# A change to a kernel

A Trainium2 kernel in Tile. Each change is traced through the code before it is run; then its result is given, and at the end why.

## The inputs

From the reference program:

~~~python
D_MODEL = 1024
BATCH = 1
SEQ = 512
DEPTH = 1
DEC_BATCH = 1
DEC_SEQ = 1024
PAST_LEN = 128
GRID_W = 64
HEAD_DIM = 64
RMS_EPS = 1e-6
NEG_INF = -1e30
NA_HEADS = 8
NA_WIN_ROWS = 8
NA_WIN_COLS = 16
NA_COL_BLOCK = 16
NA_KEY_COLS = NA_COL_BLOCK + NA_WIN_COLS
DIFF_HEADS = 4
DIFF_Q_BLOCK = 128
DIL_PAIRS = ((128, 1), (512, 4), (2048, 16))
DIL_GROUPS = 3
DIL_HEADS = 4
DIL_Q_BLOCK = 64
A_W = NA_HEADS * HEAD_DIM
B_QK = DIFF_HEADS * 2 * HEAD_DIM
B_W = DIFF_HEADS * 2 * HEAD_DIM
C_QKV = DIL_GROUPS * DIL_HEADS * HEAD_DIM
C_W = DIL_HEADS * HEAD_DIM
N_BRANCH = 3
IN_SPLITS = (A_W, A_W, A_W, A_W, B_QK, B_QK, B_W, B_W, C_QKV, C_QKV, C_QKV, C_W, N_BRANCH * D_MODEL)
IN_WIDTH = 4 * A_W + 2 * B_QK + 2 * B_W + 3 * C_QKV + C_W + N_BRANCH * D_MODEL
kernel_name = 'hybrid_natten_diff_dilated_encoder'
_drawn_inputs = setup_inputs
def setup_inputs(seed: int = 0) -> dict:
    key = jax.random.key(seed)
    ks = jax.random.split(key, 13)
    f32 = jnp.float32
    nrm = lambda k_, shape: jax.random.normal(k_, shape, dtype=f32)
    return {
        'x_prompt': nrm(ks[0], (BATCH, SEQ, D_MODEL)),
        'x_sample': nrm(ks[1], (DEC_BATCH, DEC_SEQ, D_MODEL)),
        'g_norm': 1.0 + 0.05 * nrm(ks[2], (DEPTH, D_MODEL)),
        'w_in': nrm(ks[3], (DEPTH, D_MODEL, IN_WIDTH)) * D_MODEL ** -0.5,
        'b_gate': 0.1 * nrm(ks[4], (DEPTH, N_BRANCH, D_MODEL)),
        'rpb': 0.1 * nrm(ks[5], (DEPTH, NA_HEADS, 2 * NA_WIN_ROWS - 1, 2 * NA_WIN_COLS - 1)),
        'lam_qk': 0.1 * nrm(ks[6], (DEPTH, 4, HEAD_DIM)),
        'g_diff': 1.0 + 0.05 * nrm(ks[7], (DEPTH, 2 * HEAD_DIM)),
        'w_br_a': nrm(ks[8], (DEPTH, A_W, D_MODEL)) * A_W ** -0.5,
        'w_br_b': nrm(ks[9], (DEPTH, B_W, D_MODEL)) * B_W ** -0.5,
        'w_br_c': nrm(ks[10], (DEPTH, C_W, D_MODEL)) * C_W ** -0.5,
        'w_out': nrm(ks[11], (DEPTH, D_MODEL, D_MODEL)) * D_MODEL ** -0.5,
        'g_final': 1.0 + 0.05 * nrm(ks[12], (D_MODEL,)),
    }
def setup_inputs(seed=0):
    import zlib
    import numpy as np
    out = dict(_drawn_inputs(seed))
    spreads = {}
    factors = {'b_gate': 5.637, 'rpb': 8.0, 'g_diff': 4.317}
    for name, (base, spread) in spreads.items():
        noise = np.random.default_rng([zlib.crc32(name.encode()), seed]).standard_normal(out[name].shape)
        drawn = base * np.exp(spread * noise) if base else spread * noise
        out[name] = __import__('jax').numpy.asarray(drawn.astype(out[name].dtype))
    for name, factor in factors.items():
        out[name] = (out[name] * factor).astype(out[name].dtype)
    return out
~~~

## The kernel

This version passes the check below. Parts that the changes do not touch are left out, as marked.

~~~python
from contextlib import ExitStack
import numpy as np
import concourse.bass as bass
import concourse.tile as tile
from concourse import mybir
F32 = mybir.dt.float32
F32R = mybir.dt.float32r
BF16 = mybir.dt.bfloat16
AF = mybir.ActivationFunctionType
OP = mybir.AluOpType
PSUM = bass.MemoryType.PSUM
DRAM = bass.MemoryType.DRAM
BIG = 1e30
EPS = 1e-6
D = 1024
INW = 9728
NTOK = 1536
QA, KA, VA, ZA = 0, 512, 1024, 1536
QB, KB, VB, ZB = 2048, 2560, 3072, 3584
QC, KC, VC, ZC, GL = 4096, 4864, 5632, 6400, 6656
SLOPE_B = [2.0 ** (-2 * (h + 1)) for h in range(4)]
KSTART = (0, 8, 24, 32)
# ... lines 23 to 27 left out
    def band(rel, ok, slope, dil):
        t = -slope * (dil * np.abs(rel)).astype(np.float32)
        return np.where(ok, t, np.float32(-BIG)).astype(np.float32) * np.float32(8)
# ... lines 31 to 53 left out
def rows(a, off, dims):
    return bass.AP(tensor=a.tensor, offset=a.offset + off, ap=[list(d) for d in dims])
class Buf:
    def __init__(self, prog, tag, shape, dtype, name):
        self.prog, self.tag, self.shape, self.dtype, self.name = prog, tag, list(shape), dtype, name
        self.free = int(np.prod(shape[1:]))
        self.seq = self.slot = self.real = None
        self.left = 0
        self.acc, self.last = [], []
class View:
    def __init__(self, buf, ap, chain=()):
        self.buf, self.ap, self.chain = buf, ap, chain
    def _next(self, ap, step):
        return View(self.buf, ap, self.chain + (step,))
    def __getitem__(self, idx):
        return self._next(self.ap[idx], lambda r: r[idx])
    def rearrange(self, pat, **kw):
        return self._next(self.ap.rearrange(pat, **kw), lambda r: r.rearrange(pat, **kw))
    def bitcast(self, dt):
        return self._next(self.ap, lambda r: r.bitcast(dt))
    def rows(self, off, dims):
        return self._next(rows(self.ap, off, dims), lambda r: rows(r[:], off, dims))
    def real(self):
        r = self.buf.real
        for f in self.chain:
            r = f(r)
        return r if self.chain else r[:]
    def size(self):
        n = 1
        for _, k in self.ap.ap[1:]:
            n *= k
        return n
    def box(self):
        off, dims = self.ap.offset, [list(d) for d in self.ap.ap]
        if self.buf.tag in ("dram",):
            return 0, 1, off, off + sum(s * (n - 1) for s, n in dims) + 1
        f = self.buf.free
        p0, f0 = off // f, off % f
        return p0, p0 + dims[0][1], f0, f0 + sum(s * (n - 1) for s, n in dims[1:]) + 1
def overlap(a, b):
    return a[0] < b[1] and b[0] < a[1] and a[2] < b[3] and b[2] < a[3]
def inside(a, b):
    return b[0] <= a[0] and a[1] <= b[1] and b[2] <= a[2] and a[3] <= b[3]
# ... lines 97 to 100 left out
    def __init__(self, prog, name, real):
        self.prog, self.name, self.real = prog, name, real
    def __getattr__(self, meth):
        def call(*args, **kw):
            self.prog.record(self, meth, args, kw)
        return call
class Program:
# ... lines 108 to 125 left out
    def template(self, shape, dtype):
        key = (tuple(shape), str(dtype))
        if key not in self.templates:
            self.templates[key] = self.scratch.dram_tensor(f"t{len(self.templates)}", list(shape), dtype,
                                                           kind="Internal").ap()
        return self.templates[key]
    def tile(self, tag, shape, dtype, name=None):
        b = Buf(self, tag, shape, dtype, name or tag)
        if tag in self.nseq:
            b.seq = self.nseq[tag]
            self.nseq[tag] += 1
        else:
            self.statics.append(b)
        return View(b, self.template(shape, dtype))
    def any(self, *ways):
        op = self.record(*ways[0])
        op.ways = [(e.name, m, ar, k, self.price(e.name, m, ar, k)) for e, m, ar, k in ways]
# ... lines 143 to 188 left out
    def operands(self, args, kw):
        outs = [kw["out"]] if "out" in kw else [args[0]]
        if kw.get("accum_out") is not None:
            outs.append(kw["accum_out"])
        ins = [x for x in list(args) + list(kw.values()) if isinstance(x, View) and all(x is not o for o in outs)]
        return outs, ins
    def price(self, eng, meth, args, kw):
# ... lines 196 to 212 left out
        if eng == "ACT":
            src = args[1].buf.tag in PSUM_TAGS
            return n * 0.000833 + (0.051 if src else 0.094) + 0.093 * (len(views) - 2), LAT, 0
        if eng == "DVE":
            psum = any(v.buf.tag in PSUM_TAGS for v in views)
# ... lines 218 to 227 left out
    def order(self):
# ... lines 229 to 240 left out
        def offer(o):
            if len(o.ways) == 1:
                load[o.eng] += o.cost
            for w in o.ways:
                heapq.heappush(ready[w[0]], (o.prio, o.idx, o))
# ... lines 246 to 250 left out
        def can(o):
# ... lines 252 to 257 left out
            for t, seqs in tags.items():
                if sorted(seqs) != list(range(nxt[t], nxt[t] + len(seqs))) or used[t] + len(seqs) > self.caps[t][1]:
                    return False
            for c, n in classes.items():
# ... lines 262 to 267 left out
        def way(o, e):
            return next(w for w in o.ways if w[0] == e)
        def better(o, e):
            mine = now + load[e] + way(o, e)[4][0]
            return any(w[0] != e and max(busy[w[0]], now) + load[w[0]] + w[4][0] < mine - eps for w in o.ways)
# ... lines 273 to 347 left out
    def emit(self, pools, static_pool, dram_pool):
        order = self.order()
        for b in self.statics:
            p = dram_pool if b.tag == "dram" else static_pool
            b.real = p.tile(b.shape, b.dtype, name=b.name, tag=f"{b.name}_{id(b)}")
        engs = {"SP": self.nc.sync, "ACT": self.nc.scalar, "DVE": self.nc.vector, "POOL": self.nc.gpsimd,
                "PE": self.nc.tensor}
        def val(x):
            return x.real() if isinstance(x, View) else x
        for o in order:
            for b in o.first:
# ... lines 359 to 361 left out
                b.real = pools[c][b.slot].tile(b.shape, b.dtype, tag=c, name=b.name)
            IDS.append((self.nc.next_id(), o))
            getattr(engs[o.eng], o.meth)(*[val(x) for x in o.args], **{k: val(x) for k, x in o.kw.items()})
LAT = 0.3
AHEAD = 600
SE = ["P"] * 4
LE = ["P", "D", "P", "D", "D", "D", "D"]
RESERVE = {"e": 2}
HS_AT = 25
DIRECT = 1
P_AT = list(range(12))
S_AT = [12 + 2 * i for i in range(12)]
SLOTS = {"k9": (2, 9216), "k8": (11, 8192), "k4": (15, 4096), "k2": (18, 2048), "k1": (3, 1024), "b": (8, 2048)}
CAPS = {"tab": ("k9", 2), "x": ("k9", 1), "wo9": ("k9", 1), "ybl": ("k9", 1), "tpl": ("k9", 1),
        "th": ("k8", 10), "v": ("k8", 1), "f": ("k8", 2), "fs": ("k8", 1), "p01": ("k8", 2), "yh": ("k8", 4), "wo8": ("k8", 3),
        "tp": ("k4", 7), "tl": ("k4", 4), "xp": ("k4", 4), "raw": ("k4", 3), "qk": ("k4", 7), "e": ("k4", 3),
        "stg": ("k4", 2), "vp": ("k4", 2), "gf": ("k4", 1), "pre": ("k4", 4), "yl": ("k8", 2), "ych": ("k4", 7),
        "wol": ("k4", 4), "mh": ("k4", 2), "ml": ("k4", 2), "mr": ("k4", 2), "xt": ("k4", 3),
        "tpb": ("k2", 6), "ws": ("k2", 3), "wh": ("k2", 3), "wl": ("k2", 3), "c": ("k2", 5),
        "pt": ("k2", 3), "ft": ("k2", 2), "y": ("k2", 2), "bb": ("k2", 2), "stp": ("k2", 2),
        "ycl": ("k2", 3), "yraw": ("k4", 4), "g": ("k2", 8), "mb": ("k2", 2), "wb": ("k1", 3)}
for _t, (_n, _w) in {"rstd": (2, 1), "ss": (2, 1), "ss2": (3, 2), "st": (4, 4), "cz": (4, 2), "stb": (4, 6),
                     "czb": (4, 4), "ssb": (4, 2), "st2": (2, 32), "s2n": (2, 32), "st1": (2, 32), "cmb": (1, 96),
                     "ff": (1, 32)}.items():
    SLOTS["s_" + _t] = (_n, 4 * _w)
    CAPS[_t] = ("s_" + _t, _n)
PSUM_TAGS = {"p": 2, "s": 3, "t": 2, "o": 1}
for _t, _n in PSUM_TAGS.items():
    CAPS[_t] = ("b", _n)
def build(ctx, tc, a):
    nc = tc.nc
    pg = Program(tc, nc, SLOTS, CAPS)
    act, dve, pool, pe = pg.act, pg.dve, pg.pool, pg.pe
    dma = pg.sync.dma_start
    def static(shape, name):
        return pg.tile("static", shape, F32, name)
    def load(dst, src, off, dims):
        dma(dst, src.rows(off, dims) if isinstance(src, View) else rows(src, off, dims))
    def pt_tile():
        return pg.tile("pt", [128, 512], F32)
    def small(n, tag):
        return pg.tile(tag, [128, n], F32)
    def copy(dst, src, scale=None, engines="AD"):
        ways = []
        if "A" in engines:
            ways.append((act, "activation", (dst, src, AF.Copy), {} if scale is None else {"scale": scale}))
        if "D" in engines and scale is None:
            ways.append((dve, "tensor_copy", (dst, src), {}))
        elif "D" in engines:
            ways.append((dve, "tensor_scalar", (dst, src, scale, None), {"op0": OP.mult}))
        pg.any(*ways)
    def tt(dst, x, y, op, engines="DP"):
        pg.any(*[({"D": dve, "P": pool}[e], "tensor_tensor", (dst, x, y), {"op": op}) for e in engines])
    def split(hi, lo, x, scale=None, psum=False, lo_on="DP"):
        copy(hi, x, scale)
        if scale is None:
            tt(lo, x, hi.bitcast(F32), OP.subtract, "D" if psum else lo_on)
        else:
            dve.scalar_tensor_tensor(lo, x, scale, hi.bitcast(F32), op0=OP.mult, op1=OP.subtract)
    ident = static([128, 128], "ident")
    dma(ident, a["c_ident"])
    mhalf = static([128, 4], "mhalf")
    pool.memset(mhalf, -0.5)
# ... lines 425 to 427 left out
    E = pg.tile("dram", [8, 48, 15, 32], F32, "E")
    YG = [pg.tile("dram", [10, 128, 512], F32, f"YG{i}") for i in range(3)]
    MG = [pg.tile("dram", [8, 128, 512], F32, f"MG{i}") for i in range(3)]
    def preamble():
        load(bg, a["b_gate"], 0, [[1, 128], [1024, 3], [128, 8]])
        load(gd, a["g_diff"], 0, [[1, 128], [1, 1]])
        lq = pg.tile("pre", [128, 4, 64], F32)
        load(lq, a["lam_qk"], 0, [[0, 128], [64, 4], [1, 64]])
        dve.tensor_scalar(bg, bg, 0.5, None, op0=OP.mult)
        dve.tensor_scalar(gd, gd, 0.8, None, op0=OP.mult)
        ls = static([128, 2], "ls")
        lt = pg.tile("pre", [128, 2, 64], F32)
        for i in range(2):
            dve.tensor_tensor_reduce(out=lt[:, i], in0=lq[:, 2 * i], in1=lq[:, 2 * i + 1], scale=1.0,
                                     scalar=0.0, op0=OP.mult, op1=OP.add, accum_out=ls[:, i:i + 1])
        act.activation(ls, ls, AF.Exp)
        dve.scalar_tensor_tensor(neglam, ls[:, 1:2], -0.2, ls[:, 0:1], op0=OP.add, op1=OP.subtract)
        fill = pg.tile("pre", [128, 480], F32)
        pool.memset(fill, -8 * BIG)
        for i in range(3):
            dma(E.rows(480 * i, [[1440, 128], [1, 480]]), fill, group="E")
        rp = pg.tile("pre", [120, 31], F32)
        load(rp, a["rpb"], 0, [[31, 120], [1, 31]])
        dve.tensor_scalar(rp, rp, 8.0, None, op0=OP.mult)
        R8 = pg.tile("dram", [8, 15, 31], F32, "R8")
        dma(R8.rows(0, [[31, 120], [1, 31]]), rp)
        def part(k):
            for ct, c in ((k // 4, 4 * (k % 4) + i) for i in range(4)):
                qc = (0, 16, 48)[ct] + c
                ks = (0, 8, 32)[ct]
                qs = min(max(qc - 8, 0), 48)
                dma(E[:, ct * 16 + c, :, qs - ks:qs - ks + 16],
                    R8[:, :, qs - qc + 15:qs - qc + 31], group="Ew")
        return part
    def rstd(ss):
        r = small(1, "rstd")
        pool.tensor_scalar(r, ss, 1.0 / D, EPS, op0=OP.mult, op1=OP.add)
        pool.tensor_tensor(r, r, mhalf[:, 0:1], op=OP.pow)
        return r
    xs = {"p": rows(a["x_prompt"], 0, [[D, 512], [1, D]]), "s": rows(a["x_sample"], 0, [[D, 1024], [1, D]])}
    def load_gf(src):
        g = pg.tile("gf", [128, D], F32)
        load(g, src, 0, [[0, 128], [1, D]])
        return g
    def hprep(s):
        x = xs[s]
        n = 256 if s == "p" else 512
        gf = load_gf(a["g_norm"])
        T = {}
        if n == 256:
            t12 = pg.tile("tpl", [128, 2, 4, n], F32R)
            lo = {"t1": t12[:, 0], "t2": t12[:, 1]}
        if n == 256:
            T["b01"] = pg.tile("p01", [128, 4, n], F32R), pg.tile("p01", [128, 4, n], BF16)
        for k in ("b00", "b10", "b11", "t2", "t3", "t1", "t4"):
            hi = pg.tile("tp" if n == 256 else "th", [128, 4, n], F32R)
            if k not in ("t1", "t2", "t3"):
                l = pg.tile("tpb" if n == 256 else "tl", [128, 4, n], BF16)
            elif n == 512:
                l = pg.tile("th", [128, 4, n], F32R)
            elif k == "t3":
                l = [pg.tile("tpb", [128, 2, n], F32R) for _ in range(2)]
            else:
                l = lo[k]
            T[k] = hi, l
        yield T
        for t in range(n // 128):
            f = pg.tile("f" if n == 256 else "fs", [128, 4, 4, 128], F32)
            if n == 256:
                x2 = [pg.tile("xp", [128, D], F32) for _ in range(2)]
            else:
                x2 = pg.tile("x", [128, 2, D], F32)
                x2 = [x2[:, 0], x2[:, 1]]
            for c in range(2):
                r0 = n * c + 128 * t
                xc = x2[c]
                dma(xc, x[r0:r0 + 128])
                sq = pg.tile("ft", [128, 512], F32)
                s2 = small(2, "ss2")
                act.activation(sq, xc[:, :512], AF.Square, accum_out=s2[:, 0:1])
                sq = pg.tile("ft", [128, 512], F32)
                dve.tensor_tensor_reduce(out=sq, in0=xc[:, 512:], in1=xc[:, 512:], scale=1.0, scalar=0.0,
                                         op0=OP.mult, op1=OP.add, accum_out=s2[:, 1:2])
                ss = small(1, "ss")
                dve.tensor_tensor(ss, s2[:, 0:1], s2[:, 1:2], op=OP.add)
                r = rstd(ss)
                dve.scalar_tensor_tensor(xc, xc, r, gf, op0=OP.mult, op1=OP.mult)
                for k in range(2):
                    transpose4(f[:, 2 * c + k].rearrange("p k t -> p (k t)"),
                               [xc[:, 512 * k + 128 * i:512 * k + 128 * i + 128] for i in range(4)])
            f00, f10, f01, f11 = (f[:, i] for i in range(4))
            def put(k, src):
                c = slice(128 * t, 128 * t + 128)
                hi, lo = T[k]
                if isinstance(lo, list):
                    for i in range(2):
                        split(hi[:, 2 * i:2 * i + 2, c], lo[i][:, :, c], src[:, 2 * i:2 * i + 2])
                else:
                    split(hi[:, :, c], lo[:, :, c], src)
            yield
            put("b00", f00)
            put("b10", f10)
            put("b11", f11)
            if n == 256:
                put("b01", f01)
            tt(f00, f01, f00, OP.subtract)
            tt(f01, f11, f01, OP.subtract)
            tt(f11, f11, f00, OP.subtract)
            yield
            put("t2", f11)
            put("t3", f01)
            put("t1", f00)
            tt(f10, f11, f10, OP.subtract)
            put("t4", f10)
            yield
    def split_w(raw, lo_on="DP", half=True):
        n = raw.ap.ap[1][1]
        wh = pg.tile("wh", [128, 4, 128], F32R)[:, :n]
        wl = pg.tile("wl", [128, 4, 128], F32R)[:, :n]
        split(wh, wl, raw, lo_on=lo_on)
        ws = [wh, wl, wh]
        if half:
            ws[2] = pg.tile("wb", [128, 4, 128], BF16)[:, :n]
            copy(ws[2], raw)
        return [[w[:, k] for k in range(n)] for w in ws]
    def mm3(ps, w, xh, xl):
        n = len(xh)
        for k in range(n):
            pe.matmul(ps, w[0][k], xh[k], start=k == 0, stop=False)
        for k in range(n):
            pe.matmul(ps, w[1][k], xh[k], start=False, stop=False)
        for k in range(n):
            pe.matmul(ps, w[2][k], xl[k], start=False, stop=k == n - 1)
    def strassen(col, T, n, put, direct):
        raw = []
        for k in range(2):
            r = pg.tile("raw", [128, 4, 256], F32)
            load(r, a["w_in"], col + 512 * k * INW, [[INW, 128], [128 * INW, 4], [1, 256]])
            raw.append(r)
        a0, a1 = (raw[k][:, :, :128] for k in range(2))
        b0, b1 = (raw[k][:, :, 128:] for k in range(2))
        if direct:
            for i, (w0, w1) in enumerate(((a0, a1), (b0, b1))):
                w = [x + y for x, y in zip(split_w(w0), split_w(w1))]
                c = pg.tile("c", [128, 512], F32)
                for j in range(2):
                    ps = pg.tile("p", [128, 512], F32)[:, :n]
                    mm3(ps, w, *[[T[f"b{k // 4}{j}"][x][:, k % 4] for k in range(8)] for x in range(2)])
                    copy(c[:, n * j:n * j + n], ps)
                put(i, 0, c)
            return
        def ws(x, y, op, on):
            s = pg.tile("ws", [128, 4, 128], F32)
            tt(s, x, y, op, on)
            return s
        def mul(x, q, on):
            hi, lo = T[q]
            w = split_w(x, on, q not in ("t1", "t2", "t3"))
            ps = pg.tile("p", [128, 512], F32)[:, :n]
            mm3(ps, w, [hi[:, k] for k in range(4)],
                [lo[k // 2][:, k % 2] if isinstance(lo, list) else lo[:, k] for k in range(4)])
            return ps
        ct, left = {}, [2, 2]
        def out(i, j):
            if n == 512:
                return pg.tile("c", [128, n], F32)
            if i not in ct:
                ct[i] = pg.tile("c", [128, 2, n], F32)
            return ct[i][:, j]
        def done(i, j, c):
            left[i] -= 1
            if n == 512:
                put(i, j, c)
            elif left[i] == 0:
                put(i, 0, ct[i].rearrange("p a b -> p (a b)"))
        s1 = ws(b0, b1, OP.add, SE[0])
        s2 = ws(s1, a0, OP.subtract, SE[1])
        c00 = out(0, 0)
        p = mul(a0, "b00", LE[0])
        copy(c00, p)
        s3 = ws(a0, b0, OP.subtract, SE[2])
        c01 = out(0, 1)
        p = mul(s2, "t2", LE[1])
        tt(c01, p, c00, OP.add, "D")
        s4 = ws(a1, s2, OP.subtract, SE[3])
        p = mul(a1, "b10", LE[2])
        tt(c00, p, c00, OP.add, "D")
        done(0, 0, c00)
        c10 = out(1, 0)
        p = mul(s3, "t3", LE[3])
        tt(c10, p, c01, OP.add, "D")
        c11 = out(1, 1)
        p = mul(s1, "t1", LE[4])
        tt(c11, p, c10, OP.add, "D")
        done(1, 1, c11)
        tt(c01, p, c01, OP.add, "D")
        p = mul(b1, "t4", LE[5])
        tt(c10, c10, p, OP.subtract, "D")
        done(1, 0, c10)
        p = mul(s4, "b11", LE[6])
        tt(c01, p, c01, OP.add, "D")
        done(0, 1, c01)
    U = {s: [pg.tile("dram", [nb, 128, 512], F32, f"U{s}{i}") for i in range(INW // 128)]
         for s, nb in (("p", 1), ("s", 2))}
    def project(s, col, T, direct=False):
        n = 256 if s == "p" else 512
        def put(i, j, c):
            if col >= GL:
                k = (col - GL) // 128 + i
                act.activation(c, c, AF.Tanh, scale=0.5, bias=bg[:, k // 8, k % 8:k % 8 + 1])
            dma(U[s][col // 128 + i][j], c)
        strassen(col, T, n, put, direct)
    def fetch(s, col, L):
        if L == 512:
            t = pg.tile("stp", [128, 512], F32)
            dma(t, U[s][col // 128][0])
        else:
            t = pg.tile("stg", [128, 1024], F32)
            dma(t.rearrange("p (b t) -> p b t", b=2), U[s][col // 128].rearrange("b p t -> p b t"))
        return t
    def nat(t, p0=0, p1=128):
        return t[p0:p1]
    def cls(t, p0=0, p1=128):
        return t[p0:p1].rearrange("p (c j m) -> p c j m", c=4, j=4)
    def src_view(x, view, p0=0, p1=128):
        return x[p0:p1].rearrange("p (m j c) -> p c j m", j=4, c=4) if view is cls else x[p0:p1]
    def pieces(x, view, L):
        if view != "blk":
            return [(lambda t, p0, p1: src_view(t, view, p0, p1), lambda t, p0, p1: view(t, p0, p1))]
        return [(lambda t, p0, p1, s=s: t[p0:p1, s:s + 512].rearrange("p (r b c) -> p b r c", b=4, c=16),
                 lambda t, p0, p1, s=s: t[p0:p1, s:s + 512].rearrange("p (b r c) -> p b r c", b=4, c=16))
                for s in range(0, L, 512)]
    def qk_tiles(n, L, dt=F32R):
        if L == 1024:
            return [pg.tile("qk", [128, 1024], dt) for _ in range(n)]
        out = []
        while len(out) < n:
            t = pg.tile("qk", [128, 2, 512], dt)
            out += [t[:, 0], t[:, 1]]
        return out[:n]
    def q_tiles(x, L, view, scale=None):
        q = qk_tiles(2, L)
        for f, g in pieces(x, view, L):
            for j in range(2):
                s, d = 64 * j, 64 - 64 * j
                split(g(q[j], s, s + 64), g(q[j], d, d + 64), f(x, s, s + 64), scale)
        return q
    def k_tiles(x, L, view):
        kh = qk_tiles(2, L)
        kl = qk_tiles(1, L)[0]
        for j in range(2):
            s, d = 64 * j, 64 - 64 * j
            for f, g in pieces(x, view, L):
                split(g(kh[j], s, s + 64), g(kl, s, s + 64), f(x, s, s + 64))
                copy(g(kh[j], d, d + 64), f(x, s, s + 64))
        return kh, kl
    def v_tile(L):
        return pg.tile("v", [128, 16, 128], F32) if L == 1024 else pg.tile("vp", [128, 8, 128], F32)
    def flat(v):
        return v.rearrange("p a c -> p (a c)")
    def transpose4(dst, srcs):
        ps = pg.tile("t", [128, 512], F32)
        for i, s in enumerate(srcs):
            pe.transpose(ps[:, 128 * i:128 * i + 128], s, ident)
        n = 128 * len(srcs)
        copy(dst, ps[:, :n])
    def z_tile(s, col, b):
        y = pg.tile("y", [128, 512], F32)
        dma(y, U[s][col // 128][b])
        t = pg.tile("ft", [128, 512], F32)
        act.activation(t, y, AF.Tanh, scale=0.5)
        dve.scalar_tensor_tensor(y, t, 1.0, y, op0=OP.add, op1=OP.mult)
        return y
    def e_tile():
        return pg.tile("e", [128, 1024], F32)
    def store_yg(s, b, chunk, y):
        dma(YG[b if s == "p" else 1 + b][chunk], y)
    def qk_scores(pss, q, kh, kl, qv, kv):
        for j in range(2):
            pe.matmul(pss[j], qv(q[j]), kv(kh[j]), start=True, stop=False)
        for j in range(2):
            s = slice(64 * j, 64 * j + 64)
            pe.matmul(pss[j], qv(q[j])[s], kv(kl)[s], start=False, stop=True)
    def transposed(es, n):
        if n <= 256:
            pt = pt_tile()
            transpose4(pt[:, :2 * n], [ej[:, 128 * i:128 * i + 128] for ej in es for i in range(n // 128)])
            return pt[:, :n], pt[:, n:2 * n]
        out = []
        for ej in es:
            out.append(pt_tile())
            transpose4(out[-1][:, :n], [ej[:, 128 * i:128 * i + 128] for i in range(n // 128)])
        return out
    def pv(dst, vs, pts):
        n = len(vs)
        for i in range(n):
            for j in range(2):
                s = slice(64 * j, 64 * j + 64)
                pe.matmul(dst[s], vs[i][:, s], pts[j][i], start=i == 0, stop=i == n - 1)
    def softmax_e(e, ps, bias, scale, st):
        dve.tensor_tensor_reduce(out=e, in0=ps, in1=bias, scale=scale, scalar=3e38,
                                 op0=OP.add, op1=OP.min, accum_out=st[:, 0:1])
        act.activation(e, e, AF.Exp, scale=-1.0, bias=st[:, 0:1], accum_out=st[:, 1:2])
    def mixer_a(sq, u, L):
        nh = L // 512
        nk = 12 if nh == 2 else 8
        n = nk * 32
        c0 = 128 * u
        tb = []
        for j in range(2):
            h = 2 * u + j
            t_ = pg.tile("tab", [128, 2304], F32)
            if nh == 2:
                pool.memset(t_, -8 * BIG)
            t = t_[:, :nh * 3 * nk * 32].rearrange("p (s c k) -> p s c k", s=nh, c=3)
            for s in range(nh):
                for r8 in range(8):
                    r = 8 * s + r8
                    rs = min(max(r - 4, 0), 8 * nh - 8)
                    k0 = rs - 4 * s
                    load(t[16 * r8:16 * r8 + 16, s, :, 32 * k0:32 * k0 + 256], E,
                         h * 48 * 480 + (rs - r + 7) * 32, [[480, 16], [16 * 480, 3], [1, 256]])
            tb.append(t)
        q = q_tiles(fetch(sq, QA + c0, L), L, "blk")
        kh, kl = k_tiles(fetch(sq, KA + c0, L), L, nat)
        v = v_tile(L)
        x = fetch(sq, VA + c0, L)
        for b in range(nh):
            sv = x[:, 512 * b:512 * b + 512].rearrange("p (r c) -> p r c", c=64)
            for g in range(2):
                vt = pg.tile("ft", [128, 512], F32)
                for cb in range(2 * g, 2 * g + 2):
                    copy(vt[:, 256 * (cb % 2):256 * (cb % 2) + 256].rearrange("p (r c) -> p r c", c=32),
                         sv[:, :, KSTART[cb]:KSTART[cb] + 32])
                transpose4(flat(v[:, 8 * b + 4 * g:8 * b + 4 * g + 4]),
                           [vt[:, 128 * i:128 * i + 128] for i in range(4)])
        for s in range(nh):
            o = pg.tile("o", [128, 512], F32)
            y = z_tile(sq, ZA + c0, s)
            for cb in range(4):
                ct = (0, 1, 1, 2)[cb]
                e = e_tile()
                st = small(4, "st")
                cz = small(2, "cz")
                pss = [pg.tile("s", [128, 512], F32)[:, :n] for _ in range(2)]
                qk_scores(pss, q, kh, kl, lambda t: t[:, 512 * s + 128 * cb:512 * s + 128 * cb + 128],
                          lambda t: t.rearrange("p (r c) -> p r c", c=64)[:, 4 * s:4 * s + nk, KSTART[cb]:KSTART[cb] + 32])
                es = [e[:, 512 * j:512 * j + n] for j in range(2)]
                for j in range(2):
                    softmax_e(es[j], pss[j], tb[j][:, s, ct], -0.125, st[:, 2 * j:2 * j + 2])
                    dve.reciprocal(cz[:, j:j + 1], st[:, 2 * j + 1:2 * j + 2])
                    dve.tensor_scalar(es[j], es[j], cz[:, j:j + 1], None, op0=OP.mult)
                pts = transposed(es, n)
                m = nk // 4
                pv(o[:, 128 * cb:128 * cb + 128],
                   [v[:, 8 * ((s + i) // 2) + 2 * cb + (s + i) % 2] for i in range(m)],
                   [[pt[:, 128 * i:128 * i + 128] for i in range(m)] for pt in pts])
            yv = y.rearrange("p (r b c) -> p b r c", b=4, c=16)
            dve.tensor_tensor(yv, o.rearrange("p (b r c) -> p b r c", b=4, c=16), yv, op=OP.mult)
            store_yg(sq, s, u, y)
    dist = {}
    def mixer_b(sq, u, L):
        nh = L // 512
        c0 = 128 * u
        if sq not in dist:
            dist[sq] = pg.tile("tab", [128, 2304], F32)[:, :1920]
            dma(dist[sq], a["c_dist"])
        q = q_tiles(fetch(sq, QB + c0, L), L, nat, 0.125 / SLOPE_B[u])
        kh, kl = k_tiles(fetch(sq, KB + c0, L), L, nat)
# ... lines 797 to 800 left out
        for i in range(L // 128):
# ... lines 802 to 804 left out
            elif i % 2:
                pair = pg.tile("tab", [128, 2, 1024], F32)
# ... lines 807 to 809 left out
            if i % 4 == 0:
                y = z_tile(sq, ZB + c0, i // 4)
            st = small(6, "stb")
            es = []
            for hf in range(nh):
                pss = [pg.tile("s", [128, 512], F32) for _ in range(2)]
# ... lines 816 to 818 left out
                for m in range(2):
                    dve.tensor_tensor_reduce(
                        out=pair[m][:, 512 * hf:512 * hf + 512], in0=pss[m], in1=dist[sq][:, x0:x0 + 512],
                        scale=-SLOPE_B[u], scalar=3e38 if hf == 0 else st[:, m:m + 1],
                        op0=OP.add, op1=OP.min, accum_out=st[:, 2 * hf + m:2 * hf + m + 1])
            for m in range(2):
                e = pair[m]
                nm = st[:, m:m + 1] if nh == 1 else st[:, 2 + m:3 + m]
                act.activation(e[:, :L], e[:, :L], AF.Exp, scale=-1.0, bias=nm, accum_out=st[:, 4 + m:5 + m])
                es.append(e)
            cz = small(4, "czb")
            dve.reciprocal(cz[:, 0:2], st[:, 4:6])
            dve.scalar_tensor_tensor(cz[:, 2:3], st[:, 4:5], cz[:, 1:2], neglam, op0=OP.mult, op1=OP.mult)
            w = es[0]
            dve.scalar_tensor_tensor(w[:, :L], es[1][:, :L], cz[:, 2:3], w[:, :L], op0=OP.mult, op1=OP.add)
            o = pg.tile("o", [128, 512], F32)
# ... lines 835 to 840 left out
            on = pt_tile()
            ss = small(2, "ssb")
            act.activation(on[:, :128], o[:, :128], AF.Copy)
            act.activation(on[:, 128:256], on[:, :128], AF.Square, scale=cz[:, 0:1], accum_out=ss[:, 0:1])
            pool.tensor_scalar(ss[:, 1:2], ss[:, 0:1], 1.0 / 128, EPS, op0=OP.mult, op1=OP.add)
            pool.tensor_tensor(ss[:, 1:2], ss[:, 1:2], mhalf[:, 0:1], op=OP.pow)
            pool.tensor_tensor(ss[:, 0:1], ss[:, 1:2], cz[:, 0:1], op=OP.mult)
            dve.tensor_scalar(on[:, :128], on[:, :128], ss[:, 0:1], None, op0=OP.mult)
            ot = pg.tile("t", [128, 512], F32)
            pe.transpose(ot[:, :128], on[:, :128], ident)
            c = 128 * (i % 4)
            dve.scalar_tensor_tensor(y[:, c:c + 128], ot[:, :128], gd, y[:, c:c + 128], op0=OP.mult, op1=OP.mult)
            if i % 4 == 3:
                store_yg(sq, i // 4, 4 + u, y)
    def dilated(sq, u, L):
        g1 = 128 * u + 256
        g2 = 128 * u + 512
        T = L // 128
        n4 = L // 4
        nch = n4 // 128
        t2 = pg.tile("tab", [128, 2304], F32)[:, :2 * (T // 4) * (n4 + 128)].rearrange("p (j s k) -> p j s k", j=2, s=T // 4)
        for j in range(2):
            dma(t2[:, j] if T == 8 else t2[:, j, 0], a["c_cs" if T == 8 else "c_cp"][2 * u + j])
        v = v_tile(L)
        for gi, g in enumerate((g1, g2)):
            x = fetch(sq, VC + g, L)
            vt = qk_tiles(1, L, F32)[0]
            copy(cls(vt), src_view(x, cls))
            for t4 in range(T // 4):
                transpose4(flat(v[:, T * gi + 4 * t4:T * gi + 4 * t4 + 4]),
                           [vt[:, 512 * t4 + 128 * i:512 * t4 + 128 * i + 128] for i in range(4)])
        q4 = q_tiles(fetch(sq, QC + g1, L), L, cls)
        kh, kl = k_tiles(fetch(sq, KC + g1, L), L, cls)
        qk16 = pg.tile("tab" if L == 1024 else "qk", [128, 2, L], F32)
# ... lines 875 to 877 left out
        O2 = qk_tiles(1, L, F32)[0]
        st = small(32, "st2")
        for t in range(T):
            c, hf = t // nch, t % nch
            if t % 4 == 0:
                o = pg.tile("o", [128, 512], F32)
            e = e_tile()
            pss = [pg.tile("s", [128, 512], F32) for _ in range(2)]
# ... lines 886 to 892 left out
            for j in range(2):
                k = 4 * t + 2 * j
                softmax_e(es[j], pss[j][:, :n], t2[:, j, hf], -0.125, st[:, k:k + 2])
            pts = transposed(es, n)
            pv(o[:, 128 * (t % 4):128 * (t % 4) + 128], [v[:, c * nch + i] for i in range(nch)] + [v[:, T + t]],
               [[pt[:, 128 * i:128 * i + 128] for i in range(nch + 1)] for pt in pts])
            if t % 4 == 3:
                m = L // 16
                nc_ = 512 // n4
                c0 = (t // 4) * nc_
                act.activation(O2[:, :L].rearrange("p (m j c) -> p c j m", j=4, c=4)[:, c0:c0 + nc_],
                               o.rearrange("p (c j m) -> p c j m", c=nc_, j=4), AF.Copy)
        S2 = pg.tile("dram", [1024, 4], F32, "S2")
        span = L // 16
        sv = st[:, :4 * T].rearrange("p (c h f) -> p c h f", c=4, f=4)
        for j in range(4):
            p0, hf = (span * j) % 128, (span * j) // 128
            dma(S2.rows(16 * j, [[64, span], [4, 4], [1, 4]]), sv[p0:p0 + span, :, hf], group="S2")
        s2n = small(32, "s2n")
        load(s2n[:, :4 * T].rearrange("p (t f) -> p t f", f=4), S2, 0, [[4, 128], [512, T], [1, 4]])
        return O2, s2n
    def mixer_c(sq, u, L, O2, s2n):
        T = L // 128
        c0 = 128 * u
        t1 = pg.tile("tab", [128, 2304], F32)[:, :512].rearrange("p (j k) -> p j k", j=2)
        for j in range(2):
            dma(t1[:, j], a["c_c1"][2 * u + j])
        v = v_tile(L)
        x = fetch(sq, VC + c0, L)
        ps = pg.tile("t", [128, 512], F32)
# ... lines 923 to 933 left out
        O1 = qk_tiles(1, L, F32)[0]
        s1 = small(32, "st1")
        for t in range(T):
            if t % 4 == 0:
                o = pg.tile("o", [128, 512], F32)
# ... lines 939 to 943 left out
            pss = [pg.tile("s", [128, 512], F32)[:, :n] for _ in range(2)]
            qk_scores(pss, q, kh, kl, lambda x: x[:, 128 * t:128 * t + 128], lambda x: x[:, k0:k1])
            es = [e[:, 512 * j:512 * j + n] for j in range(2)]
            for j in range(2):
                k = 4 * t + 2 * j
                softmax_e(es[j], pss[j], t1[:, j, x0:x0 + n], -0.125, s1[:, k:k + 2])
            nr = [cuts[i + 1] - cuts[i] for i in range(2)]
            if nr == [128, 128]:
                pts = transposed(es, n)
            else:
                pps = pg.tile("t", [128, 512], F32)
# ... lines 955 to 963 left out
            if t % 4 == 3:
                act.activation(O1[:, 512 * (t // 4):512 * (t // 4) + 512], o, AF.Copy)
        v1 = s1[:, :4 * T].rearrange("p (t j f) -> p f j t", j=2, f=2)
        v2 = s2n[:, :4 * T].rearrange("p (t j f) -> p f j t", j=2, f=2)
        w = small(96, "cmb")
        wv = w[:, :12 * T].rearrange("p (f j t) -> p f j t", f=6, j=2)
        dve.tensor_tensor(wv[:, 0], v1[:, 0], v2[:, 0], op=OP.min)
        dve.tensor_tensor(wv[:, 1], wv[:, 0], v1[:, 0], op=OP.subtract)
        dve.tensor_tensor(wv[:, 2], wv[:, 0], v2[:, 0], op=OP.subtract)
        act.activation(w[:, 2 * T:6 * T], w[:, 2 * T:6 * T], AF.Exp)
        dve.tensor_tensor(wv[:, 3], wv[:, 1], v1[:, 1], op=OP.mult)
        dve.tensor_tensor(wv[:, 4], wv[:, 2], v2[:, 1], op=OP.mult)
        dve.tensor_tensor(wv[:, 3], wv[:, 3], wv[:, 4], op=OP.add)
        dve.reciprocal(w[:, 8 * T:10 * T], w[:, 6 * T:8 * T])
        f = small(32, "ff")
        dve.tensor_tensor(f[:, :2 * T], w[:, 2 * T:4 * T], w[:, 8 * T:10 * T], op=OP.mult)
        dve.tensor_tensor(f[:, 2 * T:4 * T], w[:, 4 * T:6 * T], w[:, 8 * T:10 * T], op=OP.mult)
        ps = pg.tile("t", [128, 512], F32)
        pe.transpose(ps[:4 * T, :128], f[:, :4 * T], ident)
        fr = pt_tile()
        dve.tensor_copy(fr[:4 * T, :128], ps[:4 * T, :128])
        FD = pg.tile("dram", [32, 128], F32, "FD")
        dma(FD[:4 * T], fr[:4 * T, :128])
        for b in range(L // 512):
            y = z_tile(sq, ZC + c0, b)
            B = [pg.tile("bb", [128, 512], F32) for _ in range(2)]
            for g in range(2):
                for j in range(2):
                    load(B[g][64 * j:64 * j + 64], FD, (2 * g + j) * L + 512 * b, [[0, 64], [1, 512]])
            sl = slice(512 * b, 512 * b + 512)
            tt(B[0], B[0], O1[:, sl], OP.mult)
            tt(B[1], B[1], O2[:, sl], OP.mult)
            tt(B[0], B[0], B[1], OP.add)
            tt(y, B[0], y, OP.mult)
            store_yg(sq, b, 8 + u, y)
    def merge():
        yg = {}
        def load_y(t, br, his, los):
            k0, n = {"c": (8, 2), "b": (4, 4), "a": (0, 4)}[br]
            yg[t, br] = [], []
            for k in range(n):
                yg[t, br][0].append(his[k])
                yg[t, br][1].append(los[k])
                if k % 2 == 0:
                    r = pg.tile("yraw", [128, 2, 512], F32)
                    dma(r, YG[t][k0 + k:k0 + k + 2].rearrange("c p t -> p c t"))
                split(his[k], los[k], r[:, k % 2])
        def chunks(tag, n, dt):
            x = pg.tile(tag, [128, n, 512], dt)
            return [x[:, k] for k in range(n)]
        for t in range(3):
            load_y(t, "c", chunks("ych", 2, F32R), chunks("ycl", 2, BF16))
        lo = chunks("ybl", 8, BF16)
        for t in range(2):
            load_y(t, "b", chunks("ych", 2, F32R) + chunks("ych", 2, F32R), lo[4 * t:4 * t + 4])
        hi = chunks("yh", 4, F32R)
        lo2 = chunks("yl", 8, BF16)
        load_y(2, "b", hi, lo2[:4])
        hi = chunks("yh", 4, F32R)
        lo = chunks("yl", 8, BF16)
        load_y(0, "a", hi, lo[:4])
        load_y(1, "a", chunks("yh", 4, F32R), lo[4:])
        load_y(2, "a", chunks("yh", 4, F32R), lo2[4:])
        for d2 in range(4):
# ... lines 1028 to 1031 left out
            for br, n in (("c", 2), ("b", 4), ("a", 4)):
                raw[br] = pg.tile("raw", [128, 4, 256], F32)
                load(raw[br][:, :n], a["w_br_" + br], 256 * d2, [[D, 128], [128 * D, n], [1, 256]])
            for i in range(2):
                d = 2 * d2 + i
                acc, w = {}, {}
                def term(br, t):
# ... lines 1039 to 1042 left out
                    g = pg.tile("g", [128, 512], F32)
                    dma(g, U["p"][gate][0] if t == 0 else U["s"][gate][t - 1])
                    pb = pg.tile("s", [128, 512], F32)
                    mm3(pb, w[br], *yg[t, br])
                    dve.scalar_tensor_tensor(g, g, 1.0, pb, op0=OP.add, op1=OP.mult)
                    if t in acc:
                        tt(acc[t], acc[t], g, OP.add)
                    else:
                        acc[t] = g
                    if br == "a":
                        dma(MG[t][d], acc[t])
                if d < 7:
                    for br in "cba":
# ... lines 1056 to 1062 left out
    def prep_wo(n):
        for k in range(2):
            raw = pg.tile("mr", [128, 4, 256], F32), pg.tile("mr", [128, 4, 256], F32)
            hi = pg.tile("wo9" if n == k == 0 else "wo8", [128, 4, 512], F32R)
            lo = pg.tile("wol", [128, 4, 512], BF16)
            for i in range(2):
                load(raw[i], a["w_out"], 512 * n + 256 * i + 512 * k * D, [[D, 128], [128 * D, 4], [1, 256]])
                split(hi[:, :, 256 * i:256 * i + 256], lo[:, :, 256 * i:256 * i + 256], raw[i])
            wo[n, k] = hi, lo
    def out_load(t):
        r = pg.tile("mr", [128, 8, 128], F32)
        dma(r, MG[t // 4].rows(128 * (t % 4), [[512, 128], [128 * 512, 8], [1, 128]]))
        mh = pg.tile("mh", [128, 8, 128], F32R)
        ml = pg.tile("ml", [128, 8, 128], F32R)
        mb = pg.tile("mb", [128, 8, 128], BF16)
        split(mh, ml, r)
        copy(mb, mh.bitcast(F32))
        x = xs["p"][128 * t:128 * t + 128] if t < 4 else xs["s"][128 * (t - 4):128 * (t - 4) + 128]
        xt = pg.tile("xt", [128, D], F32)
        dma(xt, x)
        return (mh, ml, mb), xt, small(2, "ss2")
    def out_half(st, n):
        m, xt, s2 = st
        p_ = pg.tile("s", [128, 512], F32)
        i = 0
        for mx, wx in ((0, 0), (1, 0), (2, 1)):
            for k in range(8):
                pe.matmul(p_, m[mx][:, k], wo[n, k // 4][wx][:, k % 4], start=i == 0, stop=i == 23)
                i += 1
        xv = xt[:, 512 * n:512 * n + 512]
        dve.scalar_tensor_tensor(xv, p_, 0.25, xv, op0=OP.mult, op1=OP.add)
        sq = pg.tile("ft", [128, 512], F32)
        act.activation(sq, xv, AF.Square, accum_out=s2[:, n:n + 1])
    def out_end(t, st, gf):
        m, xt, s2 = st
        yo = a["y_p"][128 * t:128 * t + 128] if t < 4 else a["y_s"][128 * (t - 4):128 * (t - 4) + 128]
        ss = small(1, "ss")
        dve.tensor_tensor(ss, s2[:, 0:1], s2[:, 1:2], op=OP.add)
        r = rstd(ss)
        for n in range(2):
            v = slice(512 * n, 512 * n + 512)
            dve.scalar_tensor_tensor(xt[:, v], xt[:, v], r, gf[:, v], op0=OP.mult, op1=OP.mult)
        dma(yo, xt)
    def mark(x):
        MARKS.append((x, len(pg.ops)))
    cols = []
    for c in range(0, 512, 256):
        cols += [QB + c, KB + c, VB + c, ZB + c]
    cols += [QC + 256, KC + 256, QC + 512, KC + 512, VC + 256, VC + 512, QC, KC, VC, ZC]
    for c in range(0, 512, 256):
        cols += [QA + c, KA + c, VA + c, ZA + c]
    cols += list(range(GL, INW, 256))
    def mixers(sq, L):
        keep = {}
        units = [lambda u=u: mixer_b(sq, u, L) for u in range(4)]
        for u in range(2):
            units.append(lambda u=u: keep.__setitem__(u, dilated(sq, u, L)))
            units.append(lambda u=u: mixer_c(sq, u, L, *keep[u]))
        return units + [lambda u=u: mixer_a(sq, u, L) for u in range(4)]
    mark("hP")
    T, *_ = hprep("p")
    for i, c in enumerate(cols):
        mark(f"P {i}")
        project("p", c, T, i < DIRECT)
        if i == 2:
            part = preamble()
        elif 2 < i < 15:
            part(i - 3)
        if i >= HS_AT:
            mark("hS")
            if i == HS_AT:
                part = hprep("s")
                TS = next(part)
            next(part, None)
            if i == 37:
                list(part)
    mp, ms = mixers("p", 512), mixers("s", 1024)
    for i, c in enumerate(cols):
        mark(f"S {i}")
        project("s", c, TS)
        for j, k in enumerate(P_AT):
            if k == i:
                mark(f"aP {j}")
                mp[j]()
        for j, k in enumerate(S_AT):
            if k == i:
                mark(f"aS {j}")
                ms[j]()
    mark("merge")
    merge()
    mark("final")
    gf = load_gf(a["g_final"])
    sts = [out_load(0), out_load(1)]
    out_half(sts[0], 0)
    out_half(sts[1], 0)
    for t in range(12):
        if t > 1:
            sts.append(out_load(t))
            out_half(sts[t], 0)
        out_half(sts[t], 1)
        out_end(t, sts[t], gf)
    static_pool = ctx.enter_context(tc.tile_pool(name="static", bufs=1))
    dram_pool = ctx.enter_context(tc.tile_pool(name="dram", bufs=1, space=DRAM))
    pools = {}
    for c, (n, _) in SLOTS.items():
        kw = {"space": PSUM} if c == "b" else {}
        pools[c] = [ctx.enter_context(tc.tile_pool(name=f"{c}_{k}", bufs=1, **kw)) for k in range(n)]
    ctx.enter_context(tc.manual_schedule())
    pg.emit(pools, static_pool, dram_pool)
MARKS = []
IDS = []
_INS = ["x_prompt", "x_sample", "g_norm", "w_in", "b_gate", "rpb", "lam_qk", "g_diff",
        "w_br_a", "w_br_b", "w_br_c", "w_out", "g_final"]
def kernel(**inputs):
    import concourse.bacc as bacc
    from concourse.bass_utils import run_bass_kernel_spmd
    nc = bacc.Bacc("TRN2", target_bir_lowering=False, num_devices=1)
    arrays = {n: np.ascontiguousarray(inputs[n]) for n in _INS}
    arrays.update(host_constants())
    a = {n: nc.dram_tensor(n, x.shape, mybir.dt.from_np(x.dtype), kind="ExternalInput").ap()
         for n, x in arrays.items()}
    a["y_p"] = nc.dram_tensor("y_p", (512, D), F32, kind="ExternalOutput").ap()
    a["y_s"] = nc.dram_tensor("y_s", (1024, D), F32, kind="ExternalOutput").ap()
# ... lines 1186 to 1192 left out
~~~

## The check

Each version is built for the chip and then run in the instruction-level simulator with its race detector on. The run must end, and the outputs must be finite and agree with the reference within bounds. A version can fail by a data race, a semaphore race, a deadlock, NaN or inf, wrong values, a read of memory that it has not written, or a refusal by the build. The simulator fills memory that was never written with NaN and refuses most reads of bytes that still belong to an earlier tile. Tile gives a tile its slot at its first write; tiles of one tag take their slots in the order in which the code first writes them, while other ready work may be reordered; a deadlock over slots is found when the kernel is built.

## Change 1, to the kernel above

~~~diff
--- before.py
+++ after.py
@@ -491,55 +491,69 @@
                 l = lo[k]
             T[k] = hi, l
         yield T
-        for t in range(n // 128):
-            f = pg.tile("f" if n == 256 else "fs", [128, 4, 4, 128], F32)
+        def put(k, src, t):
+            c = slice(128 * t, 128 * t + 128)
+            hi, lo = T[k]
+            if isinstance(lo, list):
+                for i in range(2):
+                    split(hi[:, 2 * i:2 * i + 2, c], lo[i][:, :, c], src[:, 2 * i:2 * i + 2])
+            else:
+                split(hi[:, :, c], lo[:, :, c], src)
+        def norm(t, c, f, xc):
+            r0 = n * c + 128 * t
+            dma(xc, x[r0:r0 + 128])
+            sq = pg.tile("ft", [128, 512], F32)
+            s2 = small(2, "ss2")
+            act.activation(sq, xc[:, :512], AF.Square, accum_out=s2[:, 0:1])
+            sq = pg.tile("ft", [128, 512], F32)
+            dve.tensor_tensor_reduce(out=sq, in0=xc[:, 512:], in1=xc[:, 512:], scale=1.0, scalar=0.0,
+                                     op0=OP.mult, op1=OP.add, accum_out=s2[:, 1:2])
+            ss = small(1, "ss")
+            dve.tensor_tensor(ss, s2[:, 0:1], s2[:, 1:2], op=OP.add)
+            r = rstd(ss)
+            dve.scalar_tensor_tensor(xc, xc, r, gf, op0=OP.mult, op1=OP.mult)
+            for k in range(2):
+                transpose4(f[:, 2 * c + k].rearrange("p k t -> p (k t)"),
+                           [xc[:, 512 * k + 128 * i:512 * k + 128 * i + 128] for i in range(4)])
+        def firsts(t, f):
+            put("b00", f[:, 0], t)
+            put("b10", f[:, 1], t)
+        def seconds(t, f):
             if n == 256:
-                x2 = [pg.tile("xp", [128, D], F32) for _ in range(2)]
-            else:
-                x2 = pg.tile("x", [128, 2, D], F32)
-                x2 = [x2[:, 0], x2[:, 1]]
-            for c in range(2):
-                r0 = n * c + 128 * t
-                xc = x2[c]
-                dma(xc, x[r0:r0 + 128])
-                sq = pg.tile("ft", [128, 512], F32)
-                s2 = small(2, "ss2")
-                act.activation(sq, xc[:, :512], AF.Square, accum_out=s2[:, 0:1])
-                sq = pg.tile("ft", [128, 512], F32)
-                dve.tensor_tensor_reduce(out=sq, in0=xc[:, 512:], in1=xc[:, 512:], scale=1.0, scalar=0.0,
-                                         op0=OP.mult, op1=OP.add, accum_out=s2[:, 1:2])
-                ss = small(1, "ss")
-                dve.tensor_tensor(ss, s2[:, 0:1], s2[:, 1:2], op=OP.add)
-                r = rstd(ss)
-                dve.scalar_tensor_tensor(xc, xc, r, gf, op0=OP.mult, op1=OP.mult)
-                for k in range(2):
-                    transpose4(f[:, 2 * c + k].rearrange("p k t -> p (k t)"),
-                               [xc[:, 512 * k + 128 * i:512 * k + 128 * i + 128] for i in range(4)])
+                put("b01", f[:, 2], t)
+            put("b11", f[:, 3], t)
+        def sums(t, f):
             f00, f10, f01, f11 = (f[:, i] for i in range(4))
-            def put(k, src):
-                c = slice(128 * t, 128 * t + 128)
-                hi, lo = T[k]
-                if isinstance(lo, list):
-                    for i in range(2):
-                        split(hi[:, 2 * i:2 * i + 2, c], lo[i][:, :, c], src[:, 2 * i:2 * i + 2])
-                else:
-                    split(hi[:, :, c], lo[:, :, c], src)
-            yield
-            put("b00", f00)
-            put("b10", f10)
-            put("b11", f11)
-            if n == 256:
-                put("b01", f01)
             tt(f00, f01, f00, OP.subtract)
             tt(f01, f11, f01, OP.subtract)
             tt(f11, f11, f00, OP.subtract)
+            put("t2", f11, t)
+            put("t3", f01, t)
             yield
-            put("t2", f11)
-            put("t3", f01)
-            put("t1", f00)
+            put("t1", f00, t)
             tt(f10, f11, f10, OP.subtract)
-            put("t4", f10)
+            put("t4", f10, t)
             yield
+        if n == 256:
+            fs = [pg.tile("f", [128, 4, 4, 128], F32) for _ in range(2)]
+            for c in range(2):
+                for t in range(2):
+                    norm(t, c, fs[t], pg.tile("xp", [128, D], F32))
+                    (seconds if c else firsts)(t, fs[t])
+            yield T
+            for t in range(2):
+                yield from sums(t, fs[t])
+            return
+        yield T
+        for t in range(4):
+            f = pg.tile("fs", [128, 4, 4, 128], F32)
+            x2 = pg.tile("x", [128, 2, D], F32)
+            for c in range(2):
+                norm(t, c, f, x2[:, c])
+            yield
+            firsts(t, f)
+            seconds(t, f)
+            yield from sums(t, f)
     def split_w(raw, lo_on="DP", half=True):
         n = raw.ap.ap[1][1]
         wh = pg.tile("wh", [128, 4, 128], F32R)[:, :n]
@@ -1120,10 +1134,13 @@
             units.append(lambda u=u: mixer_c(sq, u, L, *keep[u]))
         return units + [lambda u=u: mixer_a(sq, u, L) for u in range(4)]
     mark("hP")
-    T, *_ = hprep("p")
+    part = hprep("p")
+    T = next(part)
     for i, c in enumerate(cols):
         mark(f"P {i}")
         project("p", c, T, i < DIRECT)
+        if i == 0:
+            list(part)
         if i == 2:
             part = preamble()
         elif 2 < i < 15:
~~~

### Trace

1. Hunks in order.
 - Hunk 1, in `hprep`: the old loop `for t in range(n // 128)` goes. `put` gains an argument `t`, and `norm`, `firsts`, `seconds`, `sums` are added. The prompt branch (n = 256) takes two `f` tiles at once and walks `c` outside `t`; the sample branch (n = 512) keeps its loop over four `t`. Tags touched: f, fs, xp, x, ft, ss2, ss, rstd, t, and the T tiles (tp, tpb, p01, tpl; th, tl).
 - The line `yield T` above the added `def put` is a context line.
 - Hunk 2, at the driver: `T, *_ = hprep("p")` becomes `part = hprep("p")`, `T = next(part)`, and `list(part)` runs after the project of i = 0.

2. Hunk size, to settle whether the context `yield T` stays. Old side: 3 leading context lines, 49 removed, 3 trailing, 55 in all, which matches `-491,55`. New side: `put` 8, `norm` 16, `firsts` 3, `seconds` 4, `sums` 12, the prompt branch with its `return` 10, the sample branch with its `yield T` 10, making 63, plus 6 is 69, which matches `+491,69`. The generator therefore holds three `yield T` lines: one right after the T dictionary is built, one in the prompt branch after its norms, one before the sample loop.

3. Prompt generator by hand. `T = next(part)` runs `gf = load_gf(a["g_norm"])`, which records one DMA, then makes `t12`, the `b01` pair, and the seven pairs b00, b10, b11, t2, t3, t1, t4. `pg.tile` only builds a `Buf` with `self.real = None` and takes a sequence number; it records no instruction. Next comes the first `yield T`, and `next` returns there. `norm`, `firsts` and `seconds` have not been called; they are not even defined as closures yet.

4. What the driver does next. At i = 0, `project("p", c, T, i < DIRECT)` runs with DIRECT = 1, so `strassen` takes its direct branch with n = 256. It calls
 `mm3(ps, w, *[[T[f"b{k // 4}{j}"][x][:, k % 4] for k in range(8)] for x in range(2)])`.
 For j = 0 the moving operands are T["b00"] and T["b10"], hi (x = 0) and lo (x = 1); for j = 1 they are T["b01"] and T["b11"]. That is 24 matmuls per `ps`, over two values of i and two of j. All are recorded before any `put`.

5. Who writes those bytes? The only writer is `put`, through `split(hi[:, :, c], lo[:, :, c], src)`. For the prompt it is reached only from `firsts`, `seconds` and `sums`. In the driver the generator resumes only at `if i == 0: list(part)`, which stands after `project`. Could something else fill b00 first? `hprep("s")` starts at i == HS_AT = 25 and fills its own T; the preamble at i == 2 touches bg, gd, E and R8. No line writes the prompt T tiles before the first matmuls.

6. Could the scheduler move the writes ahead? Program order is the record order of `pg`. A matmul recorded before a write of the same bytes is an earlier reader; a later `copy(hi, ...)` is then a write after a read, which a correct scheduler holds behind the matmul. The bodies of `record` and `order` are partly left out, so how they treat a buffer whose first access is a read is not printed. Under an ordering that keeps the recorded sense of the data, the matmul cannot get values from a write recorded after it. If the missing edge let the two be unordered, the read would still not be tied to that data.

7. How does the read show itself? `emit` gives a T tile's `b.real` a tile only through `for b in o.first`. If `first` counts any access, the matmul gets a fresh slot that holds no written bytes. If it counts writes only, `b.real` is still None at the matmul and `View.real` has nothing to index, so the read of the unwritten buffer stops the build by exception. In both cases the cause is a matmul reading a T tile before its first write. In the first case the simulator's fill for such bytes is NaN, so an undetected read would carry NaN through `ps` and `c` into U["p"] for the QB columns.

8. Rest of the prompt branch, once `list(part)` runs. Order (c, t) = (0,0), (0,1), (1,0), (1,1). `firsts` after c = 0 reads f[:, 0] and f[:, 1], filled by `transpose4` into `f[:, 2 * c + k]` with k = 0, 1. `seconds` after c = 1 reads f[:, 2] and f[:, 3]. The names agree with the old unpack `f00, f10, f01, f11 = (f[:, i] for i in range(4))`. Two `f` tiles fit CAPS "f" = 2; four `xp` tiles fit "xp" = 4. The second `yield T` is swallowed by `list`. `sums` keeps the values: f00 := f01 − f00, f01 := f11 − f01, f11 := f11 − f00. t2 and t3 are taken before the yield and t1 after it, and f10 is replaced last. t2, t3 and t1 are not changed between, so the moved puts read the same values. This part closes.

9. Sample generator. `TS = next(part)` stops at the first `yield T`; the following `next(part, None)` at i = 25 now only reaches the third one, a wasted step. Each of four trips yields three times: one in the loop, two from `sums`. The trips need 12 advances and i = 26 to 36 gives 11; `list(part)` at i = 37 takes what remains. `project("s", ...)` begins after the loop over all `cols`, so TS is written before use. The added yield harms nothing here.

10. `part` as a name: at i = 0 it is the generator, used up by `list(part)`; at i = 2 it is rebound to the preamble's function, at i = 25 to the sample generator. No clash is found.

11. Check of step 3 against Python: the `yield T` context line has eight spaces of indentation, the level of the function body, outside the `for k` loop and outside any branch, so it runs for n = 256 too. Nothing skips it.

12. Weighing. The reordering of norms and puts is sound, and the intent was to yield T after the b tiles are filled. The retained early `yield T` makes `next(part)` return first, so the direct product at i = 0 is recorded against b00, b10, b01 and b11 that nothing has written. This is certain on every schedule. The forecast is a read of memory never written. A NaN result or a build refusal are the other forms the same fault could take, depending on the lines left out.

Verdict before the run: it reads memory that it has not written, or goes out of bounds (chance of passing: 3 in 100).

### Result

The version read memory that it had not written, or went out of bounds.

~~~text
RuntimeError: Attempt to read data for sbuf tensor tp_553 (id: 23) accessed memory that's uninitialized
~~~

## Trying a fix

Steps 3, 5 and 12 found this fault. The message's `tp_553` (id: 23) is an SBUF tile of tag `tp`, hence a hi tile of the prompt's `T`; neither number identifies which. The repair removes the retained early `yield T`; each branch already has its own.

~~~diff
--- before.py
+++ after.py
@@ -491,5 +491,4 @@
                 l = lo[k]
             T[k] = hi, l
-        yield T
         def put(k, src, t):
             c = slice(128 * t, 128 * t + 128)
~~~

`next(part)` now stops only after both prompt columns have filled b00, b10, b01 and b11, so the direct product is recorded behind its writers. The sample branch still yields before its loop. First writes keep tag order in `tp` and `tpb`. The remaining risk is that the sums now follow project 0, so run-ahead work could take slots of k2 or k4 before t3 and t4; a count suggests that they fit, and a pass is likely. Chance of passing: 88 in 100.

The patched version passed the check.

The run confirms that the patched version, which was not run on a chip, builds without a slot deadlock and gives values within bounds. It cures the fault and gives up no part of the change: the writes of t1 to t4 are still recorded after the first product. The sample path also loses its empty advance at i = 25. One passing run does not show how much slot room in k2 or k4 is left.

## Why change 1 failed

The rule that decides the case comes from the code and the message: an operand must be recorded as written before the matmul that reads it. The passing kernel had the same early yield, but `T, *_ = hprep("p")` drained the generator first, so all the puts stood ahead of project 0. On a chip (not run) the failing version's first product would use leftover SBUF bytes and put wrong values in the first 256 QB columns of U["p"].

The trace in hindsight. The forecast was right. Steps 2 to 5 decided it, and step 11 confirmed that the early yield holds for n = 256. Step 2 is false in "49 removed": 41 lines are removed and 8 inner lines are context, which still makes 55 with the 6 outer ones. Step 9 is false in "`list(part)` at i = 37 takes what remains": `next(part, None)` also runs at i = 37, so i = 26 to 37 gives all 12 advances and `list` only ends the generator. Steps 6 and 7 rested on the left-out `record`, `order` and part of `emit`; the message settles that the tile had a place in SBUF and the simulator refused the read, rather than an exception over `None` or a NaN result. The patched version bears out step 8, which found the rest of the prompt branch sound.

To carry over. When a drained generator is replaced by a single `next`, find the first `yield` that this call reaches on that branch, and check that every tile the next consumer reads was recorded as written before it.
